# A change to a kernel

A Trainium2 kernel in Tile. Each change is traced through the code before it is run; then its result is given, and at the end why.

## The inputs

From the reference program:

~~~python
D_MODEL = 1024
BATCH = 1
SEQ = 1024
DEPTH = 1
CHUNK = 64
GLA_HEADS = 4
GLA_DK = D_MODEL // 2 // GLA_HEADS
GLA_DV = D_MODEL // GLA_HEADS
GLA_QK = GLA_HEADS * GLA_DK
GLA_V = GLA_HEADS * GLA_DV
GLA_GATE_RANK = 16
GLA_TAU = 16.0
SGU_GROUPS = 4
SGU_BLOCK = 128
SGU_WIDTH = D_MODEL
SGU_DG = SGU_WIDTH // SGU_GROUPS
D_FF = -(-8 * D_MODEL // (3 * 256)) * 256
EPS = 1e-6
IN_SPLITS = (GLA_QK, GLA_QK, GLA_V, GLA_V, GLA_GATE_RANK,
             SGU_WIDTH, SGU_WIDTH, D_MODEL, D_MODEL)
D_IN = int(sum(IN_SPLITS))
IN_OFFSETS = tuple(int(o) for o in np.cumsum(IN_SPLITS)[:-1])
kernel_name = "hybrid_gla_sgu_swiglu_sandwich"
_drawn_inputs = setup_inputs
def setup_inputs(seed: int = 0) -> dict:
    key = jax.random.key(seed)
    ks = jax.random.split(key, 20)
    L = DEPTH
    nrm = jax.random.normal
    def gain(k, shape):
        return 1.0 + 0.05 * nrm(k, shape, jnp.float32)
    return {
        "x": nrm(ks[0], (BATCH, SEQ, D_MODEL), jnp.float32),
        "norm_pre_mix": gain(ks[1], (L, D_MODEL)),
        "w_in": nrm(ks[2], (L, D_MODEL, D_IN), jnp.float32) * D_MODEL ** -0.5,
        "w_gate_up": nrm(ks[3], (L, GLA_GATE_RANK, GLA_QK), jnp.float32) * GLA_GATE_RANK ** -0.5,
        "b_gate": 0.01 * nrm(ks[4], (L, GLA_QK), jnp.float32),
        "gla_norm": gain(ks[5], (L, GLA_HEADS, GLA_DV)),
        "sgu_ln_g": gain(ks[6], (L, SGU_GROUPS, SGU_DG)),
        "sgu_ln_b": 0.02 * nrm(ks[7], (L, SGU_GROUPS, SGU_DG), jnp.float32),
        "w_spatial": nrm(ks[8], (L, SGU_GROUPS, SGU_BLOCK, SGU_BLOCK), jnp.float32) * SGU_BLOCK ** -0.5,
        "b_spatial": 1.0 + 0.02 * nrm(ks[9], (L, SGU_GROUPS, SGU_BLOCK), jnp.float32),
        "w_branch_gla": nrm(ks[10], (L, GLA_V, D_MODEL), jnp.float32) * GLA_V ** -0.5,
        "w_branch_sgu": nrm(ks[11], (L, SGU_WIDTH, D_MODEL), jnp.float32) * SGU_WIDTH ** -0.5,
        "w_out": nrm(ks[12], (L, D_MODEL, D_MODEL), jnp.float32) * D_MODEL ** -0.5,
        "norm_post_mix": gain(ks[13], (L, D_MODEL)),
        "norm_pre_ffn": gain(ks[14], (L, D_MODEL)),
        "w_ffn_in": nrm(ks[15], (L, D_MODEL, 2 * D_FF), jnp.float32) * D_MODEL ** -0.5,
        "w_ffn_out": nrm(ks[16], (L, D_FF, D_MODEL), jnp.float32) * D_FF ** -0.5,
        "norm_post_ffn": gain(ks[17], (L, D_MODEL)),
    }
def setup_inputs(seed=0):
    import zlib
    import numpy as np
    out = dict(_drawn_inputs(seed))
    spreads = {}
    factors = {}
    for name, (base, spread) in spreads.items():
        noise = np.random.default_rng([zlib.crc32(name.encode()), seed]).standard_normal(out[name].shape)
        drawn = base * np.exp(spread * noise) if base else spread * noise
        out[name] = __import__('jax').numpy.asarray(drawn.astype(out[name].dtype))
    for name, factor in factors.items():
        out[name] = (out[name] * factor).astype(out[name].dtype)
    return out
~~~

## The kernel

This version passes the check below. Parts that the changes do not touch are left out, as marked.

~~~python
from contextlib import ExitStack
import concourse.bass as bass
import concourse.tile as tile
from concourse import mybir
from concourse.masks import make_identity
from concourse._compat import with_exitstack
F32 = mybir.dt.float32
F32R = mybir.dt.float32r
AF = mybir.ActivationFunctionType
ALU = mybir.AluOpType
PSUM = bass.MemoryType.PSUM
DRAM = bass.MemoryType.DRAM
P = 128
D = 1024
S = 1024
KT = D // P
NT = S // P
HEADS = 4
DK = 128
DV = 256
DFF = 2816
NF = DFF // P
EPS = 1e-6
OQ, OK, OV, OR, OA, OU, OSV, OG1, OG2 = 0, 512, 1024, 2048, 3072, 3088, 4112, 5136, 6160
@with_exitstack
def hybrid_block(ctx, tc, I, out):
    nc = tc.nc
    x = I["x"][0]
    w_in = I["w_in"][0]
    cst = ctx.enter_context(tc.tile_pool(name="cst", bufs=1))
    pa = ctx.enter_context(tc.tile_pool(name="pa", bufs=14))
    pw = ctx.enter_context(tc.tile_pool(name="pw", bufs=4))
    pr = ctx.enter_context(tc.tile_pool(name="pr", bufs=4))
    pl = ctx.enter_context(tc.tile_pool(name="pl", bufs=2))
    px = ctx.enter_context(tc.tile_pool(name="px", bufs=11))
    py = ctx.enter_context(tc.tile_pool(name="py", bufs=2))
    pst = ctx.enter_context(tc.tile_pool(name="pst", bufs=3))
    pm = ctx.enter_context(tc.tile_pool(name="pm", bufs=8))
    ps = ctx.enter_context(tc.tile_pool(name="ps", bufs=4, space=PSUM))
    pt = ctx.enter_context(tc.tile_pool(name="pt", bufs=4, space=PSUM))
    pd = ctx.enter_context(tc.tile_pool(name="pd", bufs=1, space=DRAM))
    def dram(name, shape):
        return pd.tile(shape, F32, tag=name, name=name)
    kd_d = dram("kd_d", [HEADS, P, S])
    u_d = dram("u_d", [KT, P, S])
    o_d = dram("o_d", [KT, P, S])
    g1_d = dram("g1_d", [KT, P, S])
    g2_d = dram("g2_d", [KT, P, S])
    yg_d = dram("yg_d", [KT, P, S])
    ys_d = dram("ys_d", [KT, P, S])
    m_d = dram("m_d", [KT, P, S])
    x1_d = dram("x1_d", [NT, P, D])
    f_d = dram("f_d", [2, NF, P, 512])
    def big(dt, name):
        return pa.tile([P, 4, 512], dt, tag="A", name=name)
    def slot(name, shape=(P, 1024), dt=F32):
        return px.tile(list(shape), dt, tag="X", name=name)
    def load(name, src, shape=(P, 1024)):
        t = pl.tile(list(shape), F32, tag="L", name=name)
        nc.sync.dma_start(out=t, in_=src)
        return t
    def bank(name):
        return ps.tile([P, 512], F32, tag="mm", name=name)
    def tbank(name):
        return pt.tile([P, 512], F32, tag="tp", name=name)
    def small(name, shape):
        return pm.tile(shape, F32, tag="m", name=name)
    def split(hi, lo, src):
        a = nc.scalar.activation(hi, src, AF.Copy)
        return a, nc.vector.tensor_tensor(out=lo, in0=src, in1=hi, op=ALU.subtract)
    def by4(t):
        return t.rearrange("p (a b) -> p a b", a=4)
    def gain(name):
        return load(f"gain_{name}", I[name][0][None, :].broadcast_to([P, 1024]))
    mhalf = cst.tile([P, 8], F32, name="mhalf")
    nc.gpsimd.memset(mhalf, -0.5)
    ident = cst.tile([P, P], F32, name="ident")
    make_identity(nc, ident)
    def power(rs):
        nc.gpsimd.tensor_tensor(out=rs, in0=rs, in1=mhalf[:, : rs.shape[-1]], op=ALU.pow)
    def rsqrt_mean(ss, n, name):
        rs = small(f"rs_{name}", [P, ss.shape[-1]])
        nc.vector.tensor_scalar(out=rs, in0=ss, scalar1=1.0 / n, scalar2=EPS, op0=ALU.mult, op1=ALU.add)
        power(rs)
        return rs
    def prod3(acc, lh, ll, rh, rl, first, last, onto=False):
        nc.tensor.matmul(acc, lhsT=lh, rhs=rh, start=first, stop=False, skip_group_check=onto)
        nc.tensor.matmul(acc, lhsT=lh, rhs=rl, start=False, stop=False, skip_group_check=onto)
        nc.tensor.matmul(acc, lhsT=ll, rhs=rh, start=False, stop=last, skip_group_check=onto)
    class Background:
        def __init__(self):
            self.tasks = []
        def add(self, gen):
            self.tasks.append(gen)
            return gen
        def step(self, n):
            while n > 0 and self.tasks:
                try:
                    next(self.tasks[0])
                    n -= 1
                except StopIteration:
                    self.tasks.pop(0)
        def need(self, gen):
            while any(t is gen for t in self.tasks):
                self.step(1)
        def drain(self):
            while self.tasks:
                self.step(1)
    bg = Background()
    class Operands:
        def __init__(self, name):
            self.name = name
            self.raw = {}
            self.hl = {}
        def quad(self, r, c):
            if (r, c) not in self.raw:
                self.raw[r, c] = big(F32, f"{self.name}raw{r}{c}")
            return self.raw[r, c]
        def put(self, m, src, cols):
            if m not in self.hl:
                self.hl[m] = (big(F32R, f"{self.name}h{m}"), big(F32R, f"{self.name}l{m}"))
            hi, lo = self.hl[m]
            return split(hi[:, :, cols], lo[:, :, cols], src)
        def tile(self, row, tt):
            r = tt // 4
            cols = slice((tt % 4) * P, (tt % 4) * P + P)
            for c in range(2):
                b = tbank(f"tp_{self.name}{tt}{c}")
                for j in range(4):
                    nc.tensor.transpose(b[:, j * P : (j + 1) * P], row[:, (c * 4 + j) * P : (c * 4 + j + 1) * P], ident)
                nc.scalar.activation(self.quad(r, c)[:, :, cols], by4(b), AF.Copy)
        def sum(self, m, x, y, op, cols, eng):
            t = py.tile([P, 4, P], F32, tag="Y", name=f"{self.name}s{m}")
            eng.tensor_tensor(out=t, in0=x[:, :, cols], in1=y[:, :, cols], op=op)
            self.put(m, t, cols)
        def second(self, tt):
            cols = slice((tt % 4) * P, (tt % 4) * P + P)
            self.put(4, self.raw[1, 1][:, :, cols], cols)
            self.sum(2, self.raw[1, 0], self.raw[1, 1], ALU.add, cols, nc.vector)
        def first(self, tt):
            cols = slice((tt % 4) * P, (tt % 4) * P + P)
            self.after = self.put(3, self.raw[0, 0][:, :, cols], cols)
        def sum5(self, tt):
            cols = slice((tt % 4) * P, (tt % 4) * P + P)
            self.sum(5, self.raw[0, 0], self.raw[0, 1], ALU.add, cols, nc.vector)
        def sum1(self, tt):
            cols = slice((tt % 4) * P, (tt % 4) * P + P)
            self.sum(1, self.raw[0, 0], self.raw[1, 1], ALU.add, cols, nc.vector)
        def rest(self):
            a11, a12, a21, a22 = self.raw[0, 0], self.raw[0, 1], self.raw[1, 0], self.raw[1, 1]
            s7 = [slot(f"{self.name}s7{i}", (P, 2, 512)) for i in range(2)]
            self.last = nc.gpsimd.tensor_tensor(out=a21, in0=a21, in1=a11, op=ALU.subtract)
            for i in range(2):
                two = slice(2 * i, 2 * i + 2)
                nc.vector.tensor_tensor(out=s7[i], in0=a12[:, two], in1=a22[:, two], op=ALU.subtract)
            hi, lo = big(F32R, f"{self.name}h6"), big(F32R, f"{self.name}l6")
            self.hl[6] = (hi, lo)
            for i in range(2):
                two = slice(2 * i, 2 * i + 2)
                split(hi[:, two], lo[:, two], a21[:, two])
            hi, lo = big(F32R, f"{self.name}h7"), big(F32R, f"{self.name}l7")
            self.hl[7] = (hi, lo)
            for i in range(2):
                two = slice(2 * i, 2 * i + 2)
                split(hi[:, two], lo[:, two], s7[i])
            self.raw = {}
    ORDER = (4, 2, 3, 5, 1, 6, 7)
    class Pair:
        def __init__(self, name, W, c0, c1, done):
            self.name, self.W, self.c0, self.c1, self.done = name, W, c0, c1, done
            self.w = {}
            self.raw = None
            self.park = {}
            self.out = [None, None]
        def fetch(self):
            self.raw = []
            for k in range(2):
                t = pr.tile([P, 4, 256], F32, tag="raw", name=f"raw_{self.name}{k}")
                rows = self.W[k * 512 : (k + 1) * 512, :].rearrange("(k p) c -> p k c", p=P)
                if self.c1 == self.c0 + P:
                    nc.sync.dma_start(out=t, in_=rows[:, :, self.c0 : self.c0 + 256])
                else:
                    nc.sync.dma_start(out=t[:, :, 0:P], in_=rows[:, :, self.c0 : self.c0 + P])
                    nc.sync.dma_start(out=t[:, :, P:256], in_=rows[:, :, self.c1 : self.c1 + P])
                self.raw.append(t)
        def prepare(self, m, early):
            a, b = self.raw
            w11, w12, w21, w22 = a[:, :, 0:P], a[:, :, P:256], b[:, :, 0:P], b[:, :, P:256]
            ops = {2: (w11,), 5: (w22,), 4: (w21, w11, ALU.subtract), 3: (w12, w22, ALU.subtract),
                   1: (w11, w22, ALU.add), 6: (w11, w12, ALU.add), 7: (w21, w22, ALU.add)}[m]
            src = ops[0]
            if len(ops) == 3:
                src = py.tile([P, 4, P], F32, tag="Y", name=f"wsum_{self.name}{m}")
                eng = nc.gpsimd if early else nc.vector
                eng.tensor_tensor(out=src, in0=ops[0], in1=ops[1], op=ops[2])
            w = pw.tile([P, 2, 4, P], F32R, tag="w", name=f"w_{self.name}{m}")
            split(w[:, 0], w[:, 1], src)
            self.w[m] = w
        def product(self, m, A):
            hi, lo = A.hl[m]
            w = self.w.pop(m)
            base = {6: 3, 7: 1}.get(m)
            acc = self.park[base, "bank"] if base else bank(f"{self.name}_m{m}")
            for k in range(4):
                prod3(acc, w[:, 0, k], w[:, 1, k], hi[:, k], lo[:, k], base is None and k == 0, k == 3, base is not None)
            self.collect(m, acc)
        def collect(self, m, acc):
            pk = self.park
            T1, T2 = slice(0, 512), slice(512, 1024)
            def emit(col, half, in0, in1):
                if self.out[col] is None:
                    self.out[col] = slot(f"{self.name}_o{col}")
                o = self.out[col][:, T2 if half else T1]
                nc.vector.tensor_tensor(out=o, in0=in0, in1=in1, op=ALU.add)
                self.done(self, col, half, o)
# ... lines 216 to 237 left out
    LEAD = 2
# ... lines 239 to 258 left out
        def fetch(self, n):
            while self.fetched < min(n, len(self.order)):
                self.order[self.fetched].fetch()
                self.fetched += 1
        def prepare(self, n):
            while self.ready < min(n, len(self.todo)):
                p, m = self.todo[self.ready]
                self.fetch(self.order.index(p) + 1)
                p.prepare(m, self.ready < self.hold)
                self.ready += 1
        def run(self, n=None, fill=0):
            end = len(self.todo) if n is None else min(len(self.todo), self.at + n)
            while self.at < end:
                p, m = self.todo[self.at]
                self.prepare(self.at + 1 + LEAD)
                if self.at >= self.hold:
                    self.fetch(self.order.index(p) + 2)
                p.product(m, self.A)
                self.at += 1
                bg.step(fill)
    ones = cst.tile([P, 1], F32, name="ones")
    nc.vector.memset(ones, 1.0)
    zero = cst.tile([P, 1], F32, name="zero")
    nc.vector.memset(zero, 0.0)
    later = cst.tile([P, P], F32, name="later")
# ... lines 284 to 288 left out
    laterr = cst.tile([P, P], F32R, name="laterr")
    nc.vector.tensor_copy(laterr, later)
    chunks = cst.tile([P, 2], F32, name="chunks")
# ... lines 292 to 294 left out
    chunksr = cst.tile([P, 2], F32R, name="chunksr")
    nc.vector.tensor_copy(chunksr, chunks)
    decay = cst.tile([P, HEADS, NT * 2], F32, name="decay")
    vecs = cst.tile([P, 24], F32, name="vecs")
    ln_g, ln_b, gn = vecs[:, 0:8], vecs[:, 8:16], vecs[:, 16:24]
    A = Operands("a")
    def norm_tile(tt):
        xt = xts[tt]
        a = slot(f"a_{tt}")
        ss = small(f"ss_{tt}", [P, 1])
        nc.scalar.activation(a, xt, AF.Square, accum_out=ss)
        rs = rsqrt_mean(ss, D, f"a{tt}")
        nc.vector.scalar_tensor_tensor(out=a, in0=xt, scalar=rs, in1=g_pre, op0=ALU.mult, op1=ALU.mult)
        A.tile(a, tt)
    def store(dst, t):
        nc.gpsimd.dma_start(out=dst, in_=t)
    def to_dram(func, dst, base):
        def done(p, col, half, o):
            nc.scalar.activation(o, o, func)
            if (col, half) in ((0, 0), (1, 1)):
                store(dst[base + col], p.out[col])
        return done
    heads = [dict() for _ in range(HEADS)]
    groups = [dict() for _ in range(4)]
    def kq_done(h):
        def done(p, col, half, o):
            if col == 1:
                nc.scalar.activation(o, o, AF.Copy, scale=DK ** -0.5)
            if (col, half) == (0, 0):
                heads[h]["k"], heads[h]["q"] = p.out
                heads[h]["kt"] = bg.add(k_rows(h))
        return done
    def v_done(h):
        def done(p, col, half, o):
            if (col, half) == (0, 0):
                heads[h]["vT"] = p.out
                heads[h]["scan"] = bg.add(scan(h))
        return done
    def r_done(h):
        def done(p, col, half, o):
            nc.scalar.activation(o, o, AF.Silu)
            if (col, half) in ((0, 0), (1, 1)):
                bg.need(heads[h]["scan"])
                t = load(f"ot_{h}{col}", o_d[h * 2 + col])
                nc.vector.tensor_tensor(out=t, in0=t, in1=p.out[col], op=ALU.mult)
                store(yg_d[h * 2 + col], t)
        return done
    def sv_done(g):
        def done(p, col, half, o):
            nc.scalar.activation(o, o, AF.Gelu_apprx_tanh)
            if (col, half) == (0, 0):
                groups[g]["vT"] = p.out
                bg.add(spatial(g))
        return done
# ... lines 349 to 369 left out
        for half in range(2):
# ... lines 371 to 437 left out
    def scan(h):
# ... lines 439 to 442 left out
        def rows(half):
            v[half] = slot(f"v_{h}{half}", (P, 4, DV))
            for q in range(2):
                b = tbank(f"vt_{h}{half}{q}")
                for j in range(2):
                    tt = half * 4 + q * 2 + j
                    for c in range(2):
                        nc.tensor.transpose(b[:, (j * 2 + c) * P : (j * 2 + c + 1) * P],
                                            hd["vT"][c][:, tt * P : (tt + 1) * P], ident)
                nc.scalar.activation(v[half][:, q * 2 : q * 2 + 2, :], b.rearrange("p (a b) -> p a b", a=2), AF.Copy)
                yield
        def update(tt):
            ubs = [tbank(f"u_{h}{tt}{c}") for c in range(2)]
            for j in range(2):
                for c in range(2):
                    part = slice(c * 64, c * 64 + 64)
                    nc.tensor.matmul(ubs[c][:, j * DV : (j + 1) * DV],
                                     lhsT=hd["kk"][part, (tt + j) * P : (tt + j + 1) * P],
                                     rhs=v[(tt + j) // 4][part, (tt + j) % 4, :], start=True, stop=True)
            return ubs
        for half in range(2):
            yield from rows(half)
        on = None
        for tt in range(NT):
# ... lines 467 to 470 left out
            for c in range(2):
                st = pst.tile([P, DV], F32, tag="st", name=f"st_{h}{tt}{c}")
# ... lines 473 to 513 left out
    def mixer_constants():
# ... lines 515 to 518 left out
        wT = cst.tile([P, 4, P], F32, name="wT")
        groups[0]["wT"] = wT
        b = tbank("wspT")
        for g in range(4):
            nc.tensor.transpose(b[:, g * P : (g + 1) * P], wsp[:, g], ident)
        nc.vector.tensor_copy(wT, by4(b))
        nc.vector.memset(wT[64:128, :, 0:64], 0.0)
        yield
        allone = slot("allone", (P, P))
        nc.vector.memset(allone, 1.0)
        rb = tbank("rowsum")
        nc.tensor.matmul(rb, lhsT=allone, rhs=wT.rearrange("p a b -> p (a b)"), start=True, stop=True)
        bsp = slot("bsp", (P, 4, P))
        nc.sync.dma_start(out=bsp, in_=I["b_spatial"][0:1].broadcast_to([P, 4, P]))
        bias = slot("bias", (P, 8, P))
        groups[0]["bias"] = bias
        for ct in range(8):
            g = ct // 2
            nc.vector.scalar_tensor_tensor(out=bias[:, ct], in0=rb[:, g * P : (g + 1) * P],
                                           scalar=ln_b[:, ct : ct + 1], in1=bsp[:, g], op0=ALU.mult, op1=ALU.add)
        yield
    def spatial(g):
        vT = groups[g]["vT"]
        wT, bias = groups[0]["wT"], groups[0]["bias"]
        vns = []
        for half in range(2):
            vn = slot(f"vn_{g}{half}", (P, 4, DV))
            for q in range(2):
                b = tbank(f"st_{g}{half}{q}")
                for j in range(2):
                    tt = half * 4 + q * 2 + j
                    for c in range(2):
                        nc.tensor.transpose(b[:, (j * 2 + c) * P : (j * 2 + c + 1) * P],
                                            vT[c][:, tt * P : (tt + 1) * P], ident)
                mv = small(f"mv_{g}{half}{q}", [P, 2, 2])
                bs = small(f"bs_{g}{half}{q}", [P, 2, 6])
                for j in range(2):
                    nc.vector.bn_stats(out=bs[:, j], in_=b[:, j * DV : (j + 1) * DV])
                    nc.vector.bn_aggr(out=mv[:, j], in_=bs[:, j])
                rs = small(f"rsv_{g}{half}{q}", [P, 2])
                nc.vector.tensor_scalar(out=rs, in0=mv[:, :, 1], scalar1=EPS, scalar2=None, op0=ALU.add)
                power(rs)
                for j in range(2):
                    nc.vector.tensor_scalar(out=vn[:, q * 2 + j], in0=b[:, j * DV : (j + 1) * DV],
                                            scalar1=mv[:, j, 0:1], scalar2=rs[:, j : j + 1], op0=ALU.subtract,
                                            op1=ALU.mult)
                yield
            vns.append(vn)
        yield
        yield
        for half in range(2):
            vn = vns[half]
            ut = load(f"ut_{g}{half}", u_d[g * 2 : g * 2 + 2, :, half * 512 : half * 512 + 512].rearrange("k p t -> p k t"),
                      (P, 2, 512))
            y = slot(f"ys_{g}{half}", (P, 2, 512))
            for c in range(2):
                ct = g * 2 + c
                mb = tbank(f"mx_{g}{half}{c}")
                for j in range(4):
                    nc.tensor.matmul(mb[:, j * P : (j + 1) * P], lhsT=vn[:, j, c * P : (c + 1) * P], rhs=wT[:, g],
                                     start=True, stop=True)
                nc.vector.scalar_tensor_tensor(out=by4(y[:, c]), in0=by4(mb), scalar=ln_g[:, ct : ct + 1],
                                               in1=bias[:, ct : ct + 1, :].broadcast_to([P, 4, P]), op0=ALU.mult,
                                               op1=ALU.add)
                yield
            nc.vector.tensor_tensor(out=y, in0=y, in1=ut, op=ALU.mult)
            store(ys_d[g * 2 : g * 2 + 2, :, half * 512 : half * 512 + 512].rearrange("k p t -> p k t"), y)
    def pair(kind, i):
        off, dst, func = {"su": (OU, u_d, AF.Gelu_apprx_tanh), "g1": (OG1, g1_d, AF.Sigmoid),
                          "g2": (OG2, g2_d, AF.Sigmoid), "v": (OV, None, None), "r": (OR, None, None),
                          "sv": (OSV, None, None), "kq": (OK, None, None)}[kind]
        done = {"kq": kq_done, "v": v_done, "r": r_done, "sv": sv_done}
        d = done[kind](i) if kind in done else to_dram(func, dst, i * 2)
        if kind == "kq":
            return Pair(f"kq{i}", w_in, OK + i * P, OQ + i * P, d)
        return Pair(f"{kind}{i}", w_in, off + i * 256, off + i * 256 + P, d)
    plan = [("su", 0), ("su", 1), ("kq", 0), ("v", 0), ("kq", 1), ("v", 1), ("su", 2), ("kq", 2), ("v", 2), ("su", 3),
            ("kq", 3), ("v", 3), ("g1", 0), ("r", 0), ("sv", 0), ("g1", 1), ("r", 1), ("sv", 1), ("g1", 2), ("r", 2),
            ("sv", 2), ("g1", 3), ("r", 3), ("sv", 3), ("g2", 0), ("g2", 1), ("g2", 2), ("g2", 3)]
    stream = Stream([pair(k, i) for k, i in plan], A, True)
    xts = {}
    with tc.manual_schedule(engines={mybir.EngineType.SP}):
        g_row = slot("g_row", (1, D))
        nc.sync.dma_start(out=g_row, in_=I["norm_pre_mix"][0:1, :])
        for q in (2, 3, 0, 1):
            xx = pa.tile([P, 2, D], F32, tag="A", name=f"xx_{q}")
            for i in range(2):
                tt = q * 2 + i
                nc.sync.dma_start(out=xx[:, i], in_=x[tt * P : (tt + 1) * P, :])
                xts[tt] = xx[:, i]
                if tt == 7:
# ... lines 610 to 615 left out
    for j in range(2):
        b = tbank(f"gb_{j}")
        nc.tensor.matmul(b, lhsT=one_row, rhs=g_row[:, j * 512 : j * 512 + 512], start=True, stop=True)
        nc.vector.tensor_copy(g_pre[:, j * 512 : j * 512 + 512], b)
    for tt in (4, 5, 6, 7, 0, 1, 2, 3):
        norm_tile(tt)
        if tt > 3:
            A.second(tt)
        else:
            A.first(tt)
        if tt == 5:
# ... lines 627 to 632 left out
    for tt in (0, 1, 2, 3):
        A.sum5(tt)
    stream.run(1)
    for tt in (0, 1, 2, 3):
# ... lines 637 to 639 left out
    stream.run(6)
    heads[0]["decays"] = bg.add(decays(*low_rank()))
    stream.run(70, 2)
    bg.add(mixer_constants())
    stream.run(None, 2)
    bg.drain()
    def weights(W, c0, tag):
        ws = []
        for i in range(2):
            raw = pr.tile([P, 4, 256], F32, tag="raw", name=f"raw_{tag}{i}")
            nc.sync.dma_start(out=raw, in_=W[i * 512 : (i + 1) * 512, c0 : c0 + 256].rearrange("(k p) c -> p k c", p=P))
            for j in range(2):
                w = pw.tile([P, 2, 2, 256], F32R, tag="w", name=f"w_{tag}{i}{j}")
                split(w[:, 0], w[:, 1], raw[:, 2 * j : 2 * j + 2])
                ws.append(w)
        return ws
    def col_tile(A, ws, c, half, name):
        acc = bank(name)
        cols = slice(c * P, c * P + P)
        for kt in range(KT):
            hi, lo = A[kt // 4][half]
            w = ws[kt // 2]
            prod3(acc, w[:, 0, kt % 2, cols], w[:, 1, kt % 2, cols], hi[:, kt % 4, :], lo[:, kt % 4, :],
                  kt == 0, kt == KT - 1)
        return acc
    def load_quads(src, name, halves):
        A = [[None, None], [None, None]]
        for half in halves:
            for q in range(2):
                hi, lo = big(F32R, f"{name}h{q}{half}"), big(F32R, f"{name}l{q}{half}")
                A[q][half] = (hi, lo)
                for i in range(2):
                    k0 = q * 4 + i * 2
                    t = load(f"{name}r{q}{half}{i}",
                             src[k0 : k0 + 2, :, half * 512 : half * 512 + 512].rearrange("k p t -> p k t"), (P, 2, 512))
                    split(hi[:, i * 2 : i * 2 + 2], lo[:, i * 2 : i * 2 + 2], t)
        return A
    ysT = load_quads(ys_d, "ys", (0, 1))
    wb = I["w_branch_sgu"][0]
    for j in range(4):
        w = weights(wb, j * 256, f"bs{j}")
        for c in range(2):
            ct = j * 2 + c
            gt = slot(f"g2t_{ct}")
            nc.sync.dma_start(out=gt, in_=g2_d[ct])
            for half in range(2):
                acc = col_tile(ysT, w, c, half, f"bs_{ct}{half}")
                cols = slice(half * 512, half * 512 + 512)
                nc.vector.tensor_tensor(out=gt[:, cols], in0=acc, in1=gt[:, cols], op=ALU.mult)
            store(m_d[ct], gt)
    ygT = load_quads(yg_d, "yg", (1, 0))
    wb = I["w_branch_gla"][0]
    mT = [[None, None], [None, None]]
    for j in range(4):
        w = weights(wb, j * 256, f"bg{j}")
        for half in (1, 0):
            if j % 2 == 0:
                mT[j // 2][half] = (big(F32R, f"mh{j}{half}"), big(F32R, f"ml{j}{half}"))
            hi, lo = mT[j // 2][half]
            for c in range(2):
                ct = j * 2 + c
                acc = col_tile(ygT, w, c, half, f"bg_{ct}{half}")
                gt = slot(f"g1t_{ct}{half}", (P, 2, 512))
                cols = slice(half * 512, half * 512 + 512)
                nc.sync.dma_start(out=gt[:, 0], in_=g1_d[ct, :, cols])
                nc.sync.dma_start(out=gt[:, 1], in_=m_d[ct, :, cols])
                m = py.tile([P, 512], F32, tag="Y", name=f"m_{ct}{half}")
                nc.vector.tensor_tensor(out=m, in0=acc, in1=gt[:, 0], op=ALU.mult)
                nc.vector.tensor_tensor(out=m, in0=m, in1=gt[:, 1], op=ALU.add)
                split(hi[:, ct % 4], lo[:, ct % 4], m)
    def wide_weights(W, rows, j, tag, pools):
        ws = []
        for i in range(0, len(rows), 2):
            raw = pr.tile([P, 2, 512], F32, tag="raw", name=f"raw_{tag}{i}")
            r0 = rows[i] * P
            nc.sync.dma_start(out=raw, in_=W[r0 : r0 + 2 * P, j * 512 : (j + 1) * 512].rearrange("(k p) c -> p k c", p=P))
            for k in range(2):
                pool, tg = pools(rows[i + k])
                w = pool.tile([P, 2, 512], F32R, tag=tg, name=f"w_{tag}{i + k}")
                split(w[:, 0], w[:, 1], raw[:, k])
                ws.append(w)
        return ws
    def scaled_half(mix, ss, acc, j, g):
        cols = slice(j * 512, j * 512 + 512)
        junk = py.tile([P, 512], F32, tag="Y", name="junk")
        nc.scalar.activation(junk, acc, AF.Square, accum_out=ss[:, j : j + 1])
        nc.vector.tensor_tensor(out=mix[:, cols], in0=acc, in1=g[:, cols], op=ALU.mult)
    def both(ss, name):
        nc.vector.tensor_tensor(out=ss[:, 2:3], in0=ss[:, 0:1], in1=ss[:, 1:2], op=ALU.add)
        return rsqrt_mean(ss[:, 2:3], D, name)
    def gain_slot(name):
        t = slot(f"gain_{name}")
        nc.sync.dma_start(out=t, in_=I[name][0:1, :].broadcast_to([P, D]))
        return t
    g_pm = gain_slot("norm_post_mix")
    g_pf = gain_slot("norm_pre_ffn")
    Hs = Operands("h")
    wf = I["w_ffn_in"][0]
    fpend = {}
    def f_done(i):
        def done(p, col, half, o):
            if col == 0 and half == 1 and i < 2:
                with tc.issue_after(Hs.after[0].ins):
                    nc.scalar.activation(o, o, AF.Silu)
            elif col == 0:
                nc.scalar.activation(o, o, AF.Silu)
            if half in fpend.setdefault(i, {}):
                a, b = p.out[0], p.out[1]
                cols = slice(half * 512, half * 512 + 512)
                nc.vector.tensor_tensor(out=a[:, cols], in0=a[:, cols], in1=b[:, cols], op=ALU.mult)
                store(f_d[half, i], a[:, cols])
            fpend[i][half] = True
        return done
    fstream = Stream([Pair(f"f{i}", wf, i * P, DFF + i * P, f_done(i)) for i in range(NF)], Hs, True)
    mixes = {}
    wo = I["w_out"][0]
    late = []
    for half, j, fin in ((1, 0, False), (1, 1, True), (0, 1, False), (0, 0, True)):
        w = wide_weights(wo, list(range(KT)), j, f"wo{half}{j}", lambda k: (pw, "w") if k < 4 else (px, "X"))
        for tt in range(half * 4, half * 4 + 4):
            acc = bank(f"wo_{tt}{j}")
            c = slice((tt % 4) * P, (tt % 4) * P + P)
            for kt in range(KT):
                hi, lo = mT[kt // 4][half]
                prod3(acc, hi[:, kt % 4, c], lo[:, kt % 4, c], w[kt][:, 0], w[kt][:, 1], kt == 0, kt == KT - 1)
                if kt == 3 and len(late) >= (2 if fin else 1):
                    late.pop(0)()
            if not fin:
                mixes[tt] = (slot(f"mix_{tt}"), small(f"ssm_{tt}", [P, 4]))
            if tt == 3 and fin:
                fstream.prepare(2)
            mix, ss = mixes[tt]
            scaled_half(mix, ss, acc, j, g_pm)
            if fin:
                xt = load(f"xr_{tt}", x[tt * P : (tt + 1) * P, :])
                rs = both(ss, f"pm{tt}")
                nc.vector.scalar_tensor_tensor(out=xt, in0=mix, scalar=rs, in1=xt, op0=ALU.mult, op1=ALU.add)
                store(x1_d[tt], xt)
                nc.scalar.activation(mix, xt, AF.Square, accum_out=ss[:, 3:4])
                rs = rsqrt_mean(ss[:, 3:4], D, f"pf{tt}")
                nc.vector.scalar_tensor_tensor(out=mix, in0=xt, scalar=rs, in1=g_pf, op0=ALU.mult, op1=ALU.mult)
                def after(mix=mix, tt=tt):
                    Hs.tile(mix, tt)
                    if tt > 3:
                        Hs.second(tt)
                    else:
                        Hs.first(tt)
                late.append(after)
    late.pop(0)()
    late.pop(0)()
    fstream.run(3)
    fstream.prepare(6)
    for tt in range(4):
        Hs.sum5(tt)
    fstream.run(2)
    for tt in range(4):
        Hs.sum1(tt)
    fstream.run(1)
    Hs.rest()
    fstream.run()
    g_po = gain_slot("norm_post_ffn")
    w2 = I["w_ffn_out"][0]
    HOLD = 6
    mixes = {}
    def load_f(half):
        fT = []
        for f0 in range(0, NF, 4):
            n = min(4, NF - f0)
            hi, lo = big(F32R, f"fh{half}{f0}"), big(F32R, f"fl{half}{f0}")
            for i in range(0, n, 2):
                t = load(f"fr{half}{f0}{i}", f_d[half, f0 + i : f0 + i + 2].rearrange("k p t -> p k t"), (P, 2, 512))
                split(hi[:, i : i + 2], lo[:, i : i + 2], t)
            fT.append((hi, lo))
        return fT
    fT = load_f(1)
    for half, j, fin in ((1, 0, False), (1, 1, True), (0, 1, False), (0, 0, True)):
        w = []
        accs = [bank(f"fo_{half}{j}{t}") for t in range(4)]
        def fmul(f, t):
            hi, lo = fT[f // 4]
            prod3(accs[t], hi[:, f % 4, t * P : (t + 1) * P], lo[:, f % 4, t * P : (t + 1) * P], w[f][:, 0],
                  w[f][:, 1], f == 0, f == NF - 1)
        last = half == 0 and fin
        cut = NF - HOLD if last else NF - 2
        for f in range(0, NF, 2):
            w += wide_weights(w2, [f, f + 1], j, f"w2{half}{j}{f}", lambda k: (px, "X") if last and k >= cut else (pw, "w"))
            if f < cut:
                for ff in (f, f + 1):
                    for t in range(4):
                        fmul(ff, t)
        now = fT
        if last:
            xlast = pa.tile([P, 2, D], F32, tag="A", name="xlast")
        if fin and half == 1:
            nxt = load_f(0)
        for t in range(4):
            tt = half * 4 + t
            fT = now
            for f in range(cut, NF):
                fmul(f, t)
            if not fin:
                mixes[tt] = (slot(f"y_{tt}"), small(f"ssy_{tt}", [P, 3]))
            mix, ss = mixes[tt]
            scaled_half(mix, ss, accs[t], j, g_po)
            if fin:
                if half == 1 or t > 1:
                    xt = xlast[:, t - 2] if last else slot(f"x1_{tt}")
                    nc.sync.dma_start(out=xt, in_=x1_d[tt])
                else:
                    xt = load(f"x1_{tt}", x1_d[tt])
                rs = both(ss, f"po{tt}")
                for q in (1, 0):
                    cols = slice(q * 512, q * 512 + 512)
                    nc.vector.scalar_tensor_tensor(out=xt[:, cols], in0=mix[:, cols], scalar=rs, in1=xt[:, cols],
                                                   op0=ALU.mult, op1=ALU.add)
                    if last:
                        nc.sync.dma_start(out=out[0, tt * P : (tt + 1) * P, cols], in_=xt[:, cols])
                if not last:
                    store(out[0, tt * P : (tt + 1) * P, :], xt)
        if fin and half == 1:
            fT = nxt
_INS = ["x", "norm_pre_mix", "w_in", "w_gate_up", "b_gate", "gla_norm", "sgu_ln_g", "sgu_ln_b", "w_spatial",
        "b_spatial", "w_branch_gla", "w_branch_sgu", "w_out", "norm_post_mix", "norm_pre_ffn", "w_ffn_in",
        "w_ffn_out", "norm_post_ffn"]
def kernel(**inputs):
    import numpy as np
    import concourse.bacc as bacc
    from concourse.bass_utils import run_bass_kernel_spmd as run
    nc = bacc.Bacc("TRN2", target_bir_lowering=False, num_devices=1)
    arrays, I = {}, {}
    for n in _INS:
        a = np.ascontiguousarray(inputs[n])
        arrays[f"in_{n}"] = a
        I[n] = nc.dram_tensor(f"in_{n}", a.shape, mybir.dt.from_np(a.dtype), kind="ExternalInput").ap()
    out = nc.dram_tensor("out_0", (1, S, D), F32, kind="ExternalOutput").ap()
    with tile.TileContext(nc, schedule_with_timeline_sim=True) as tc:
        hybrid_block(tc, I, out)
    r = run(nc, [arrays], core_ids=[0])
    return r.results[0]["out_0"]
~~~

## The check

Each version is built for the chip and then run in the instruction-level simulator with its race detector on. The run must end, and the outputs must be finite and agree with the reference within bounds. A version can fail by a data race, a semaphore race, a deadlock, NaN or inf, wrong values, a read of memory that it has not written, or a refusal by the build. The simulator fills memory that was never written with NaN and refuses most reads of bytes that still belong to an earlier tile. Tile gives a tile its slot at its first write; tiles of one tag take their slots in the order in which the code first writes them, while other ready work may be reordered; a deadlock over slots is found when the kernel is built. The race detector takes semaphore waits and drains, with what follows from them, as order. Queue order serves between TensorE's matmuls and transposes, except in the row-tile case below; on another engine it does not order a compute instruction's write after an earlier compute instruction's read, whatever the distance. It also counts as data races, when nothing orders them, two engines on one PSUM bank and 32-partition quadrant, reads included; two matmuls from different row tiles of one tiling mode into one bank and quadrant; and two Pool instructions in which different Q7 cores both read or both write the same 16 partitions, the cores being counted from each operand's start partition. A wait on an engine's compute instruction covers its earlier compute instructions. Most reads of SBUF or PSUM bytes last written under another tensor's name are refused, padding included.

## Change 1, to the kernel above

~~~diff
--- before.py
+++ after.py
@@ -50,7 +50,8 @@
     ys_d = dram("ys_d", [KT, P, S])
     m_d = dram("m_d", [KT, P, S])
     x1_d = dram("x1_d", [NT, P, D])
-    f_d = dram("f_d", [2, NF, P, 512])
+    fs_d = dram("fs_d", [7, NF // 2, P, 512])
+    ws_d = dram("ws_d", [5, NF // 2, P, 512])
     def big(dt, name):
         return pa.tile([P, 4, 512], dt, tag="A", name=name)
     def slot(name, shape=(P, 1024), dt=F32):
@@ -674,6 +675,29 @@
                              src[k0 : k0 + 2, :, half * 512 : half * 512 + 512].rearrange("k p t -> p k t"), (P, 2, 512))
                     split(hi[:, i * 2 : i * 2 + 2], lo[:, i * 2 : i * 2 + 2], t)
         return A
+    w2 = I["w_ffn_out"][0]
+    NK = NF // 2
+    WSUM = {6: 0, 7: 1, 4: 2, 3: 3, 1: 4}
+    def output_sums(k):
+        r1, r2 = slot(f"w2a_{k}"), slot(f"w2b_{k}")
+        nc.sync.dma_start(out=r1, in_=w2[k * P : (k + 1) * P, :])
+        nc.sync.dma_start(out=r2, in_=w2[(NK + k) * P : (NK + k + 1) * P, :])
+        L, R = slice(0, 512), slice(512, 1024)
+        two = lambda i: ws_d[i : i + 2, k].rearrange("i p c -> p i c")
+        t = slot(f"w2s_{k}", (P, 2, 512))
+        nc.gpsimd.tensor_tensor(out=t[:, 0], in0=r1[:, L], in1=r1[:, R], op=ALU.add)
+        nc.gpsimd.tensor_tensor(out=t[:, 1], in0=r2[:, L], in1=r2[:, R], op=ALU.add)
+        store(two(0), t)
+        yield
+        t = slot(f"w2t_{k}", (P, 2, 512))
+        nc.gpsimd.tensor_tensor(out=t[:, 0], in0=r2[:, L], in1=r1[:, L], op=ALU.subtract)
+        nc.gpsimd.tensor_tensor(out=t[:, 1], in0=r1[:, R], in1=r2[:, R], op=ALU.subtract)
+        store(two(2), t)
+        nc.gpsimd.tensor_tensor(out=r1[:, L], in0=r1[:, L], in1=r2[:, R], op=ALU.add)
+        store(ws_d[4, k], r1[:, L])
+        yield
+    for k in range(NK):
+        bg.add(output_sums(k))
     ysT = load_quads(ys_d, "ys", (0, 1))
     wb = I["w_branch_sgu"][0]
     for j in range(4):
@@ -687,6 +711,7 @@
                 cols = slice(half * 512, half * 512 + 512)
                 nc.vector.tensor_tensor(out=gt[:, cols], in0=acc, in1=gt[:, cols], op=ALU.mult)
             store(m_d[ct], gt)
+            bg.step(1)
     ygT = load_quads(yg_d, "yg", (1, 0))
     wb = I["w_branch_gla"][0]
     mT = [[None, None], [None, None]]
@@ -707,6 +732,8 @@
                 nc.vector.tensor_tensor(out=m, in0=acc, in1=gt[:, 0], op=ALU.mult)
                 nc.vector.tensor_tensor(out=m, in0=m, in1=gt[:, 1], op=ALU.add)
                 split(hi[:, ct % 4], lo[:, ct % 4], m)
+                bg.step(1)
+    bg.drain()
     def wide_weights(W, rows, j, tag, pools):
         ws = []
         for i in range(0, len(rows), 2):
@@ -735,22 +762,43 @@
     g_pf = gain_slot("norm_pre_ffn")
     Hs = Operands("h")
     wf = I["w_ffn_in"][0]
-    fpend = {}
+    FSUM = {5: 0, 2: 1, 1: 2, 7: 3, 6: 4, 3: 5, 4: 6}
+    T1, T2 = slice(0, 512), slice(512, 1024)
+    fdone = {}
     def f_done(i):
         def done(p, col, half, o):
-            if col == 0 and half == 1 and i < 2:
+            if col == 0 and half == 1 and i % NK == 0:
                 with tc.issue_after(Hs.after[0].ins):
                     nc.scalar.activation(o, o, AF.Silu)
             elif col == 0:
                 nc.scalar.activation(o, o, AF.Silu)
-            if half in fpend.setdefault(i, {}):
-                a, b = p.out[0], p.out[1]
-                cols = slice(half * 512, half * 512 + 512)
-                nc.vector.tensor_tensor(out=a[:, cols], in0=a[:, cols], in1=b[:, cols], op=ALU.mult)
-                store(f_d[half, i], a[:, cols])
-            fpend[i][half] = True
+            if (col, half) not in ((1, 1), (0, 0)):
+                return
+            f, b = p.out
+            cols = slice(half * 512, half * 512 + 512)
+            nc.vector.tensor_tensor(out=f[:, cols], in0=f[:, cols], in1=b[:, cols], op=ALU.mult)
+            if half == 1:
+                return
+            k = i % NK
+            fdone[i] = f
+            if i < NK:
+                t = slot(f"f6_{k}", (P, 512))
+                nc.gpsimd.tensor_tensor(out=t, in0=f[:, T2], in1=f[:, T1], op=ALU.subtract)
+                store(fs_d[4, k], t)
+                store(fs_d[5, k], f[:, T1])
+                return
+            e = fdone.pop(k)
+            two = lambda i: fs_d[i : i + 2, k].rearrange("i p t -> p i t")
+            t = slot(f"f52_{k}")
+            nc.gpsimd.tensor_tensor(out=t, in0=e, in1=f, op=ALU.add)
+            store(two(0), t.rearrange("p (i t) -> p i t", i=2))
+            store(fs_d[6, k], f[:, T2])
+            t = slot(f"f17_{k}", (P, 2, 512))
+            nc.gpsimd.tensor_tensor(out=t[:, 0], in0=e[:, T1], in1=f[:, T2], op=ALU.add)
+            nc.gpsimd.tensor_tensor(out=t[:, 1], in0=f[:, T1], in1=f[:, T2], op=ALU.subtract)
+            store(two(2), t)
         return done
-    fstream = Stream([Pair(f"f{i}", wf, i * P, DFF + i * P, f_done(i)) for i in range(NF)], Hs, True)
+    fstream = Stream([Pair(f"f{i}", wf, i * P, DFF + i * P, f_done(i)) for k in range(NK) for i in (k, NK + k)], Hs, True)
     mixes = {}
     wo = I["w_out"][0]
     late = []
@@ -798,66 +846,96 @@
     Hs.rest()
     fstream.run()
     g_po = gain_slot("norm_post_ffn")
-    w2 = I["w_ffn_out"][0]
-    HOLD = 6
-    mixes = {}
-    def load_f(half):
-        fT = []
-        for f0 in range(0, NF, 4):
-            n = min(4, NF - f0)
-            hi, lo = big(F32R, f"fh{half}{f0}"), big(F32R, f"fl{half}{f0}")
-            for i in range(0, n, 2):
-                t = load(f"fr{half}{f0}{i}", f_d[half, f0 + i : f0 + i + 2].rearrange("k p t -> p k t"), (P, 2, 512))
-                split(hi[:, i : i + 2], lo[:, i : i + 2], t)
-            fT.append((hi, lo))
-        return fT
-    fT = load_f(1)
-    for half, j, fin in ((1, 0, False), (1, 1, True), (0, 1, False), (0, 0, True)):
-        w = []
-        accs = [bank(f"fo_{half}{j}{t}") for t in range(4)]
-        def fmul(f, t):
-            hi, lo = fT[f // 4]
-            prod3(accs[t], hi[:, f % 4, t * P : (t + 1) * P], lo[:, f % 4, t * P : (t + 1) * P], w[f][:, 0],
-                  w[f][:, 1], f == 0, f == NF - 1)
-        last = half == 0 and fin
-        cut = NF - HOLD if last else NF - 2
-        for f in range(0, NF, 2):
-            w += wide_weights(w2, [f, f + 1], j, f"w2{half}{j}{f}", lambda k: (px, "X") if last and k >= cut else (pw, "w"))
-            if f < cut:
-                for ff in (f, f + 1):
+    HOLD = 5
+    SETS = {2: tbank, 4: bank, 3: tbank, 1: bank, 5: tbank, 7: tbank}
+    def operands(m, k0, n):
+        ra = load(f"fa{m}{k0}", fs_d[FSUM[m], k0 : k0 + n].rearrange("k p t -> p k t"), (P, n, 512))
+        rw = pr.tile([P, n, 512], F32, tag="raw", name=f"fw{m}{k0}")
+        if m in WSUM:
+            src = ws_d[WSUM[m], k0 : k0 + n].rearrange("k p c -> p k c")
+        else:
+            r, c = ((k0, 0), (NK + k0, 512))[m == 5]
+            src = w2[r * P : (r + n) * P, c : c + 512].rearrange("(k p) c -> p k c", p=P)
+        nc.sync.dma_start(out=rw, in_=src)
+        ops = []
+        for t, nm in ((ra, "a"), (rw, "w")):
+            o = pa.tile([P, 2, n, 512], F32R, tag="A", name=f"f{nm}s{m}{k0}")
+            split(o[:, 0], o[:, 1], t)
+            ops.append(o)
+        return ops
+    C, ssy, accs = {}, {}, {}
+    def quad(r, c):
+        C[r, c] = big(F32, f"c{r}{c}")
+        return C[r, c]
+    def part(r, c, t):
+        q = C[r, c][:, t]
+        if (r, t) not in ssy:
+            ssy[r, t] = small(f"ssy_{r}{t}", [P, 3])
+        junk = py.tile([P, 512], F32, tag="Y", name="junk")
+        nc.scalar.activation(junk, q, AF.Square, accum_out=ssy[r, t][:, c : c + 1])
+        nc.vector.tensor_tensor(out=q, in0=q, in1=g_po[:, c * 512 : c * 512 + 512], op=ALU.mult)
+    def final(r, t):
+        tt = r * 4 + t
+        xt = slot(f"x1_{tt}")
+        nc.sync.dma_start(out=xt, in_=x1_d[tt])
+        rs = both(ssy[r, t], f"po{tt}")
+        for c in (1, 0):
+            cols = slice(c * 512, c * 512 + 512)
+            nc.vector.scalar_tensor_tensor(out=xt[:, cols], in0=C[r, c][:, t], scalar=rs, in1=xt[:, cols], op0=ALU.mult,
+                                           op1=ALU.add)
+            if r == 0:
+                nc.sync.dma_start(out=out[0, tt * P : (tt + 1) * P, cols], in_=xt[:, cols])
+        if r == 1:
+            store(out[0, tt * P : (tt + 1) * P, :], xt)
+    def gather(m, t):
+        acc = accs[m][t]
+        tt = nc.vector.tensor_tensor
+        if m == 2:
+            nc.scalar.activation(C[1, 1][:, t], acc, AF.Copy)
+        elif m == 4:
+            nc.scalar.activation(C[0, 0][:, t], acc, AF.Copy)
+            tt(out=C[1, 0][:, t], in0=acc, in1=C[1, 1][:, t], op=ALU.add)
+            part(1, 0, t)
+        elif m == 3:
+            nc.scalar.activation(C[0, 1][:, t], acc, AF.Copy)
+            tt(out=C[1, 1][:, t], in0=acc, in1=C[1, 1][:, t], op=ALU.subtract)
+        elif m == 1:
+            tt(out=C[0, 0][:, t], in0=acc, in1=C[0, 0][:, t], op=ALU.add)
+        elif m == 5:
+            tt(out=C[0, 0][:, t], in0=C[0, 0][:, t], in1=acc, op=ALU.subtract)
+            tt(out=C[0, 1][:, t], in0=acc, in1=C[0, 1][:, t], op=ALU.add)
+            part(0, 1, t)
+        elif m == 6:
+            tt(out=C[1, 1][:, t], in0=acc, in1=C[1, 1][:, t], op=ALU.add)
+            part(1, 1, t)
+            final(1, t)
+        else:
+            tt(out=C[0, 0][:, t], in0=acc, in1=C[0, 0][:, t], op=ALU.add)
+            part(0, 0, t)
+            final(0, t)
+    for m in (2, 4, 3, 1, 5, 6, 7):
+        onto = m == 6
+        accs[m] = accs[1] if onto else [SETS[m](f"fo_{m}{t}") for t in range(4)]
+        for q in {2: ((1, 1),), 4: ((0, 0), (1, 0)), 3: ((0, 1),)}.get(m, ()):
+            quad(*q)
+        held = {}
+        def fmul(k, t):
+            a, w, j = held[k]
+            prod3(accs[m][t], a[:, 0, j, t * P : (t + 1) * P], a[:, 1, j, t * P : (t + 1) * P], w[:, 0, j], w[:, 1, j],
+                  k == 0 and not onto, k == NK - 1, onto)
+        cut = NK - HOLD if m == 7 else NK - 1
+        for k0 in range(0, NK, 2):
+            n = min(2, NK - k0)
+            a, w = operands(m, k0, n)
+            for j in range(n):
+                held[k0 + j] = (a, w, j)
+                if k0 + j < cut:
                     for t in range(4):
-                        fmul(ff, t)
-        now = fT
-        if last:
-            xlast = pa.tile([P, 2, D], F32, tag="A", name="xlast")
-        if fin and half == 1:
-            nxt = load_f(0)
+                        fmul(k0 + j, t)
         for t in range(4):
-            tt = half * 4 + t
-            fT = now
-            for f in range(cut, NF):
-                fmul(f, t)
-            if not fin:
-                mixes[tt] = (slot(f"y_{tt}"), small(f"ssy_{tt}", [P, 3]))
-            mix, ss = mixes[tt]
-            scaled_half(mix, ss, accs[t], j, g_po)
-            if fin:
-                if half == 1 or t > 1:
-                    xt = xlast[:, t - 2] if last else slot(f"x1_{tt}")
-                    nc.sync.dma_start(out=xt, in_=x1_d[tt])
-                else:
-                    xt = load(f"x1_{tt}", x1_d[tt])
-                rs = both(ss, f"po{tt}")
-                for q in (1, 0):
-                    cols = slice(q * 512, q * 512 + 512)
-                    nc.vector.scalar_tensor_tensor(out=xt[:, cols], in0=mix[:, cols], scalar=rs, in1=xt[:, cols],
-                                                   op0=ALU.mult, op1=ALU.add)
-                    if last:
-                        nc.sync.dma_start(out=out[0, tt * P : (tt + 1) * P, cols], in_=xt[:, cols])
-                if not last:
-                    store(out[0, tt * P : (tt + 1) * P, :], xt)
-        if fin and half == 1:
-            fT = nxt
+            for k in range(cut, NK):
+                fmul(k, t)
+            gather(m, t)
 _INS = ["x", "norm_pre_mix", "w_in", "w_gate_up", "b_gate", "gla_norm", "sgu_ln_g", "sgu_ln_b", "w_spatial",
         "b_spatial", "w_branch_gla", "w_branch_sgu", "w_out", "norm_post_mix", "norm_pre_ffn", "w_ffn_in",
         "w_ffn_out", "norm_post_ffn"]
~~~

### Trace

**Step 1, the diff in order.**
- DRAM: `f_d` goes; `fs_d` [7, 11, P, 512] and `ws_d` [5, 11, P, 512] come, since NF = 22.
- `output_sums(k)`: 11 background generators. Each uses X slots for r1, r2 and two sums, does Pool adds and subtracts, and stores to `ws_d`.
- `bg.step(1)` after each of 8 `ct` trips and each of 16 (j, half, c) trips, then `bg.drain()`.
- `f_done`: rewritten. It writes `fs_d` and keeps `f` in `fdone` until the partner pair. The Pair order is now 0, 11, 1, 12, ….
- Tail: seven products with accumulators from tags mm and tp, operands in tag A, raw loads in tags L and raw, four quads `C` in A, junk in Y, `ssy` and `rs` in tag m of pool `pm`, and x1 in X.

**Step 2, background count and X slots.** Each generator yields twice. A `step(1)` that meets StopIteration pops the task and goes on without spending its count, so 22 steps finish all the yields. There are 8 + 16 = 24 steps, and `drain` follows. Live X tiles are r1, r2, one sum, and gt or a bias row, under the 11 of `px`. The in-place `out=r1[:, L], in0=r1[:, L]` comes after every other reader of r1's left half, and Tile tracks the dependence. All Pool operands are SBUF fp32 starting at partition 0, so each core stays in its own 16 partitions. Legal.

**Step 3, are the sums the right ones?** Write A11 = e[T1], A21 = e[T2], A12 = f[T1], A22 = f[T2], with B as the blocks of `w2`.
- `fs_d` 0, 1 = e+f, giving A11+A12 and A21+A22. FSUM maps 5 to 0 and 2 to 1: correct.
- 2 = A11+A22 (m 1), 3 = A12−A22 (m 7), 4 = A21−A11 (m 6), 5 = A11 (m 3), 6 = A22 (m 4): correct.
- `ws_d` 0 = B11+B12 (m 6), 1 = B21+B22 (m 7), 2 = B21−B11 (m 4), 3 = B12−B22 (m 3), 4 = B11+B22 (m 1): correct.
- m 2 reads `w2` at (k0, 0), which is B11; m 5 at (NK+k0, 512), which is B22.

Every index that is read is written for all 11 values of k.

**Step 4, does `f_done` multiply finished halves?** `collect` is partly left out, so its emission order is not seen in full. `to_dram` already acts on (1,1) and (0,0) as the completing events, and `f_done` uses the same two. At half 1 it multiplies T2 and returns; at (0,0) it multiplies T1 and builds the sums. If (1,1) precedes (0,0), as `kq_done` needs when it takes all of `p.out` at (0,0), both halves are ready. `fdone.pop(k)` for i = 11 finds k = 0, put there by pair 0. The `issue_after` condition `i % NK == 0` picks pairs 0 and 11, the new first two. Live X tiles around a partner pair include e, f, b, two sums and the next pair's outputs.

**Step 5, the gather algebra.** m 2: C11 = M2. m 4: C00 = M4, C10 = M4+M2. m 3: C01 = M3, C11 = M3−M2. m 1: C00 = M1+M4. m 5: C00 −= M5, C01 = M5+M3. m 6 adds onto the banks of m 1, so `acc` = M1+M6 and C11 = M1+M6+M3−M2. m 7: C00 += M7. All four match the seven-product scheme.

**Step 6, PSUM.** Could the bits be lost between m 1 and m 6? m 1 takes all four mm banks, m 5 takes four tp banks, and m 6 passes `k == 0 and not onto`, which is False, so no start is issued. The Trainium skill's PSUM page says a matmul without the first flag adds where the bit is set, and that only TensorE changes the bits. No other matmul or transpose writes those banks between the two, so they accumulate. m 7 takes tp banks after m 5's are gathered. Closed.

**Step 7, tag A and tag raw.** An operand [P, 2, 2, 512] is 8 KiB, equal to `big`; raw and L at [P, 2, 512] are 4 KiB, equal to before. In m 7, `cut` = 11 − 5 = 6, so k = 6…10 are held: three chunks of two tiles, 6, plus at most 4 quads, so at most 10 of 14. For the others only the last chunk is held. The 14 tiles of `Hs` free as its products end. Closed.

**Step 8, tag m.** `pm = ... bufs=8`, and `small` always uses `tag="m"`, so there are eight slots. Which tiles live there in the tail?
- m 4, t = 0…3: `part(1, 0, t)` makes `ssy[1, t]`, first written by `accum_out=ssy[r, t][:, c : c + 1]`. Four tiles.
- m 5, t = 0…3: `part(0, 1, t)` makes `ssy[0, t]`. Four more, eight in all.
- Has any of the first four ended? `ssy[1, t]` still gets column 1 in `part(1, 1, t)` and is read in `final(1, t)`, both in m 6. `ssy[0, t]` lives until m 7.

So after m 5 all eight slots hold tiles with accesses still to come.

**Step 9, the ninth tile.** m 6, t = 0: `part(1, 1, 0)` writes column 1, then `final(1, 0)` calls `both`, which writes `ss[:, 2:3]` and calls `rsqrt_mean`. There, `rs = small(...)` is first written by `nc.vector.tensor_scalar(out=rs, in0=ss, ...)`. That write needs a slot of tag m. Could `ssy[1, 0]` give its own? Its last reader is this very instruction, so it is released only after the instruction has run, and the instruction cannot run without the slot.

Could another `ssy` free first? Each ends only at its own `rs` write, which needs a slot of the same tag and comes later in first-write order. `ssy[0, t]` is first written in m 5, before any `rs` of m 6, so reordering other work does not place it later. The wait is circular.

**Step 10, was this counted out before?** The removed tail had `mixes[tt] = (slot(...), small(...))` for only four tiles of one half at once, plus `rs`: five or so of eight. The change keeps both halves' statistics, eight at once, and leaves `bufs=8` untouched. No omitted line lies in the tail.

**Step 11, remaining places.** `final` loads x1 into X slots beside `g_po`, few enough. `w2` is defined early and still in scope. `pw` is unused in the tail, harmlessly. `ws_d` and `fs_d` stores precede their reads through the DRAM tiles' dependencies.

**Step 12, weighing.** The arithmetic, PSUM accumulation and the large pools close. The fault is the ninth tile of tag m at m 6, t = 0, on every schedule. The forecast is a slot deadlock found while the kernel is built, before any value is computed.

Verdict before the run: it deadlocks (chance of passing: 3 in 100).

### Result

The version deadlocked.

~~~text
DeadlockException: Deadlock detected!
Tile rs_po4_12585 (needed by I-12586, InstTensorScalarPtr from kernel.py::84) is waiting for a slot of tag 'm' of pool 'pm' (bufs=8); all of that tag's slots are held by ssy_00_12364, ssy_01_12373, ssy_02_12382, ssy_03_12391, ssy_10_11739, ssy_11_11748, ssy_12_11757, ssy_13_11766.
If the tiles on a line above must be live at the same time, raise bufs= for their tag or give some of them another tag.
  line 953, in kernel: with tile.TileContext(nc, schedule_with_timeline_sim=True) as tc:
~~~

## Trying a fix

Steps 8 and 9 found this fault: `rs_po4` is the ninth tile, and the eight holders `ssy_00` to `ssy_13` fill `bufs=8`. A repair must remove the ninth claim; a fourth column in each `ssy` tile holds `rs` without taking more SBUF.

~~~diff
--- before.py
+++ after.py
@@ -871,5 +871,5 @@
         q = C[r, c][:, t]
         if (r, t) not in ssy:
-            ssy[r, t] = small(f"ssy_{r}{t}", [P, 3])
+            ssy[r, t] = small(f"ssy_{r}{t}", [P, 4])
         junk = py.tile([P, 512], F32, tag="Y", name="junk")
         nc.scalar.activation(junk, q, AF.Square, accum_out=ssy[r, t][:, c : c + 1])
@@ -879,5 +879,9 @@
         xt = slot(f"x1_{tt}")
         nc.sync.dma_start(out=xt, in_=x1_d[tt])
-        rs = both(ssy[r, t], f"po{tt}")
+        ss = ssy[r, t]
+        nc.vector.tensor_tensor(out=ss[:, 2:3], in0=ss[:, 0:1], in1=ss[:, 1:2], op=ALU.add)
+        rs = ss[:, 3:4]
+        nc.vector.tensor_scalar(out=rs, in0=ss[:, 2:3], scalar1=1.0 / D, scalar2=EPS, op0=ALU.mult, op1=ALU.add)
+        power(rs)
         for c in (1, 0):
             cols = slice(c * 512, c * 512 + 512)
~~~

The tail now asks for exactly eight tiles of tag m, and `final` asks for none, so the cycle has no waiter. Four fp32 values take 16 bytes, less than the 48 of `bs`, so the slots do not grow. Columns 2 and 3 are written before they are read. The remaining risk is a fault in m 6 or m 7 that the deadlock hid, or a wrong value or race in the new code; the counts for A, X and PSUM close. Chance of passing: 87 in 100.

The patched version passed the check.

The run confirms that tag `m` no longer stalls the build and that the values and order pass the check; the patched version was not run on a chip. The patch cures the fault: a fourth column replaces the ninth tile. The words above that a repair must remove the ninth claim are too strict, since the message also offers a larger `bufs=` or another tag for some of the tiles. The change stays whole and no wait is added; the cost is that `final` repeats the arithmetic of `both` and `rsqrt_mean`. The printed tail shows no other place to mend.

## Why change 1 failed

The rule is the builder's: a tile needs a free slot of its tag at its first write, and a slot is freed only after the last use of the tile in it. Before the change, the tail finished one half's statistics before it made the other half's, so at most four were live and each `rs` found a slot.

On a chip. The build stops while the instructions are being ordered, so no program exists and nothing reaches a chip.

The trace in hindsight. Steps 8 and 9 decided it, and the run of the patched version bears them out.

Step 2 is false in "gt or a bias row": no bias row is live there. `bias` is read only by `spatial`, whose tasks end at the earlier `bg.drain()`. Recounts that hold: 22 yields against 24 steps, at most ten of 14 tag A tiles, `cut` 6, five or so of eight slots in the old tail.

Step 4 rests on the order inside `collect`, partly left out; the patched version leaves it unchanged and passes. The run showed no second fault.

To carry over. When a change keeps more tiles of one tag alive at once, count them against `bufs`, with every other tile of the tag that is first written before one of them can end. A tile first written by the instruction that last reads one of them is such a tile.
